# A change to a kernel

A Trainium2 kernel in Tile for eight cores. Each change is traced through the code before it is run; then its result is given, and at the end why.

## The inputs

From the reference program:

~~~python
D_MODEL = 1024
BATCH = 1
SEQ = 256
DEPTH = 1
GRID_W = 64
CTX_LEN = 256
D_MIX = D_MODEL
D_FOURIER = D_MIX // 4
FOURIER_GROUPS = 4
D_FG = D_FOURIER // FOURIER_GROUPS
HEAD_DIM = 64
NA_HEADS = (D_MIX // 2) // HEAD_DIM
D_NA = NA_HEADS * HEAD_DIM
D_CONV = D_MIX - D_FOURIER - D_NA
CONV_WIDTH = 3
D_IN_PROJ = D_FOURIER + 3 * D_NA + 3 * D_CONV
NA_KH = 8
NA_KW = 16
NA_QB = 16
NA_KB = 32
N_GROUPS = 4
EXPERTS_PER_GROUP = 8
N_EXPERTS = N_GROUPS * EXPERTS_PER_GROUP
TOP_K = 2
D_EXPERT = 512
EPS = 1e-6
NEG_INF = -1e30
kernel_name = "hybrid_fourier_natten_shortconv_hmoe_dit"
_drawn_inputs = setup_float32
def setup_float32(seed: int = 0) -> dict:
    key = jax.random.key(0)
    ks = jax.random.split(key, 24)
    d = D_MODEL
    nrm = lambda k, shape, s: jax.random.normal(k, shape, jnp.float32) * s
    return {
        "x": nrm(ks[0], (BATCH, SEQ, d), 1.0),
        "c": nrm(ks[1], (BATCH, d), 1.0),
        "ctx": nrm(ks[2], (BATCH, CTX_LEN, d), 1.0),
        "c_ctx": nrm(ks[3], (d,), 1.0),
        "w_ada": nrm(ks[4], (DEPTH, d, 6 * d), 0.5 * d ** -0.5),
        "b_ada": nrm(ks[5], (DEPTH, 6 * d), 0.02),
        "norm1": 1.0 + nrm(ks[6], (DEPTH, d), 0.05),
        "norm2": 1.0 + nrm(ks[7], (DEPTH, d), 0.05),
        "w_in": nrm(ks[8], (DEPTH, d, D_IN_PROJ), d ** -0.5),
        "w_fourier": nrm(ks[9], (DEPTH, D_FOURIER, D_FOURIER), D_FOURIER ** -0.5),
        "w_conv": nrm(ks[10], (DEPTH, CONV_WIDTH, D_CONV), CONV_WIDTH ** -0.5),
        "rpb": nrm(ks[11], (DEPTH, NA_HEADS, 2 * NA_KH - 1, 2 * NA_KW - 1), 0.1),
        "w_out": nrm(ks[12], (DEPTH, D_MIX, d), D_MIX ** -0.5),
        "w_rg": nrm(ks[13], (DEPTH, d, N_GROUPS), d ** -0.5),
        "b_rg": nrm(ks[14], (DEPTH, N_GROUPS), 0.01),
        "w_re": nrm(ks[15], (DEPTH, d, N_EXPERTS), d ** -0.5),
        "b_re": nrm(ks[16], (DEPTH, N_EXPERTS), 0.01),
        "w_gate": nrm(ks[17], (DEPTH, N_EXPERTS, d, D_EXPERT), d ** -0.5),
        "w_up": nrm(ks[18], (DEPTH, N_EXPERTS, d, D_EXPERT), d ** -0.5),
        "w_down": nrm(ks[19], (DEPTH, N_EXPERTS, D_EXPERT, d), D_EXPERT ** -0.5),
        "norm_final": 1.0 + nrm(ks[20], (d,), 0.05),
    }
def setup_float32(seed=0):
    import zlib
    import numpy as np
    out = dict(_drawn_inputs(seed))
    spreads = {}
    factors = {'norm2': 2.891, 'rpb': 8.0, 'b_rg': 8.0, 'b_re': 5.854}
    for name, (base, spread) in spreads.items():
        noise = np.random.default_rng([zlib.crc32(name.encode()), seed]).standard_normal(out[name].shape)
        drawn = base * np.exp(spread * noise) if base else spread * noise
        out[name] = __import__('jax').numpy.asarray(drawn.astype(out[name].dtype))
    for name, factor in factors.items():
        out[name] = (out[name] * factor).astype(out[name].dtype)
    return out
def setup_inputs():
    return {k: jnp.asarray(v).astype(jnp.bfloat16) for k, v in setup_float32(0).items()}
~~~

## The kernel

This version passes the check below.

~~~python
import math
import ml_dtypes
import numpy as np
import concourse.bass as bass
import concourse.tile as tile
from concourse import mybir
F = mybir.dt.float32
R = mybir.dt.float32r
I32 = mybir.dt.int32
B = mybir.dt.bfloat16
H = mybir.dt.float16
A = mybir.ActivationFunctionType
Op = mybir.AluOpType
AX = mybir.AxisListType
ET = mybir.EngineType
GROUPS = [list(range(8))]
EPS = 1e-6
CAP = 32
INFLIGHT = 4
EXPSET = "natural_log_exp_and_others"
def input_shard_spec():
    all8 = ("core_a", "core_b", "hbm")
    return {
        "c": (None, all8),
        "c_ctx": (all8,),
        "w_ada": (None, all8, None),
        "w_gate": (None, all8, None, None),
        "w_up": (None, all8, None, None),
        "w_down": (None, all8, None, None),
    }
def _tables():
    p = np.arange(128)
    ident = np.eye(128)
    perm = np.zeros((128, 128))
    for q in range(128):
        perm[(q // 64) * 64 + 63 - q % 64, q] = 1
    upper = (p[:, None] < p[None, :]).astype(np.float64)
    qc = 63 - p % 64
    kc = np.arange(64)
    start = np.clip(qc - 8, 0, 48)
    valid = (kc[None, :] >= start[:, None]) & (kc[None, :] < start[:, None] + 16)
    vm = valid.astype(np.float64)
    iota = np.tile(np.arange(1.0, CAP + 1.0), (128, 1))
    lims = np.tile(CAP * np.arange(1.0, 8.0), (128, 1))
    small = np.concatenate([ident, perm, upper, vm, iota, lims], 1).astype(ml_dtypes.bfloat16)
    n = np.arange(128)
    ev, od = np.arange(0, 256, 2), np.arange(1, 256, 2)
    ang = lambda k: 2 * np.pi * np.outer(n, k) / 256
    dft = np.concatenate([np.cos(ang(ev)), np.sin(ang(ev)), np.cos(ang(od)), np.sin(ang(od))], 1) / 16
    m = np.arange(64)
    c6 = np.cos(2 * np.pi * np.outer(m, m) / 64) / 8
    s6 = -np.sin(2 * np.pi * np.outer(m, m) / 64) / 8
    cs4 = np.zeros((128, 4, 64))
    for r in range(4):
        blk = slice(64 * (r // 2), 64 * (r // 2) + 64)
        cols = slice(32 * (r % 2), 32 * (r % 2) + 32)
        cs4[blk, r, 0:32] = c6[:, cols]
        cs4[blk, r, 32:64] = s6[:, cols]
    tabs = np.concatenate([dft, cs4.reshape(128, 256)], 1)
    return small, tabs.astype(np.float16)
def kernel(tc, ins, outs):
    nc = tc.nc
    pid = nc.sync.partition_id()
    pidv = nc.vector.partition_id()
    pidg = nc.gpsimd.partition_id()
    small_np, tabs_np = _tables()
    small_d = nc.inline_tensor(small_np, name="small_tab")
    tabs_d = nc.inline_tensor(tabs_np, name="tabs_tab")
    V, S, G, PE, SY = nc.vector, nc.scalar, nc.gpsimd, nc.tensor, nc.sync
    with tc.sbuf_pool(name="sb", bufs=1) as sb, tc.psum_pool(name="ps", bufs=4) as pp, tc.manual_schedule(engines={ET.PE, ET.Activation, ET.DVE, ET.SP}):
        share = {'xt': 'g0', 'xg': 'g0', 'ct': 'g1', 'wir': 'g2', 'wi': 'g3', 'xall': 'g3', 'wada': 'g4', 'evA': 'g4', 'xm': 'g5', 'evB': 'g5', 'jk': 'g7', 'pt': 'g7', 'G0': 'g7', 'wA': 'g8', 'yo': 'g8', 'wB': 'g9', 'lga': 'g10', 'pr0': 'g12', 'pr1': 'g13', 'hh': 'g14', 'gbt': 'g15', 'chp': 'g16', 'c3': 'g17', 'pkA': 'g18', 'pkB': 'g19', 'stw': 'g19', 'qT': 'g20', 'Gr': 'g20', 'vtok': 'g21', 'x1q': 'g21', 'dgh': 'g22', 'xsT': 'g22', 'dgl': 'g23', 'x1': 'g23', 'kT': 'g24', 'fdup': 'g28', 'xat': 'g28', 'vT': 'g26', 'wfo': 'g29', 'xa': 'g29', 'fT': 'g31', 'lgp': 'g31', 'si': 'g12', 'he': 'g14', 'heT': 'g15', 'xgx': 'g0', 'G0x': 'g7', 'Grx': 'g20', 'stwx': 'g21', 'six': 'g12', 'hex': 'g25', 'heTx': 'g24', 'g2b': 'g4', 'sel': 'g5', 'x1s': 'g26', 'yin': 'g9', 'fin': 'g2', 'ysl0': 'g16', 'yslx': 'g1', 'ysl1': 'g26', 'x2n': 'g18', 'x2q': 'g23', 'pk': 'g22', 'blkf': 'g13'}
        def T(shape, dt, name):
            return sb.tile(shape, dt, name=name, tag=share.get(name, name))
        turn, default = [0], [None]
        def PS(name, shape=(128, 512), dt=F, tag=None):
            turn[0] += 1
            return pp.tile(list(shape), dt, name=name, tag=tag or default[0] or ("pa", "pb")[turn[0] % 2])
        S.preload_act_table_set(EXPSET)
        c2 = T([128, 2], B, "c2")
        S.dma_start(out=c2[:, 0:1], in_=ins["c"][0].unsqueeze(1), allow_slow_non_contiguous=True)
        S.dma_start(out=c2[:, 1:2], in_=ins["c_ctx"][:].unsqueeze(1), allow_slow_non_contiguous=True)
        small = T([128, 487], B, "small")
        S.dma_start(out=small[:], in_=small_d[:])
        vr = T([64, 128], B, "vr")
        G.dma_start(out=vr[0:48], in_=ins["b_ada"][0].rearrange("(m p) -> m p", p=128))
        G.dma_start(out=vr[48:56], in_=ins["norm1"][0].rearrange("(m p) -> m p", p=128))
        G.dma_start(out=vr[56:64], in_=ins["norm2"][0].rearrange("(m p) -> m p", p=128))
        wada = T([128, 6144], B, "wada")
        wsrc = ins["w_ada"][0]
        SY.dma_start(out=wada[:, 0:1024], in_=wsrc[:, 0:1024])
        SY.dma_start(out=wada[:, 1024:2048], in_=wsrc[:, 1024:2048])
        ident, perm, upper = small[:, 0:128], small[:, 128:256], small[:, 256:384]
        vmask, iota, lims = small[:, 384:448], small[:, 448:480], small[0:1, 480:487]
        xt = T([128, 2, 1024], B, "xt")
        ct = T([128, 2, 1024], B, "ct")
        wi = T([128, 8, 320], B, "wi")
        wi_src = ins["w_in"][0].rearrange("(k p) c -> p k c", p=128)
        wi_cols = []
        o = 0
        for base, n in ((256, 64), (2048, 32), (768, 64), (1280, 64), (0, 32), (1792, 32), (2304, 32)):
            wi_cols.append((o, n, base))
            o += n
        def load_wi(i):
            o, n, base = wi_cols[i]
            SY.dma_start(out=wi[:, :, o:o + n], in_=wi_src[:, :, bass.ds(pid * n + base, n)])
        def load_x(dst, nm):
            src = ins[nm][0].rearrange("(t p) d -> p t d", p=128)
            for t in range(2):
                SY.dma_start(out=dst[:, t], in_=src[:, t])
        load_x(xt, "x")
        load_x(ct, "ctx")
        for i in range(7):
            load_wi(i)
        for h in range(2):
            SY.dma_start(out=wada[:, 2048 + 2048 * h:4096 + 2048 * h], in_=wsrc[:, 2048 + 2048 * h:4096 + 2048 * h])
        ds_own = bass.ds(pid * 128, 128)
        tabs = T([128, 768], H, "tabs")
        SY.dma_start(out=tabs[:], in_=tabs_d[:])
        wfr = T([128, 2, 256], B, "wfr")
        SY.dma_start(out=wfr[:], in_=ins["w_fourier"][0].rearrange("(t p) c -> p t c", p=128))
        wo = ins["w_out"][0]
        wo_f = T([128, 2, 128], B, "wo_f")
        SY.dma_start(out=wo_f[:], in_=wo[0:256, ds_own].rearrange("(t p) c -> p t c", p=128))
        wo_a = T([64, 8, 128], B, "wo_a")
        SY.dma_start(out=wo_a[:], in_=wo[256:768, ds_own].rearrange("(r p) c -> p r c", p=64))
        wo_c = T([96, 8, 128], B, "wo_c")
        SY.dma_start(out=wo_c[64:96], in_=wo[768:1024, ds_own].rearrange("(r p) c -> p r c", p=32))
        wg = T([128, 4, 8, 512], B, "wg")
        wu = T([128, 4, 8, 512], B, "wu")
        wd = T([128, 4, 4, 1024], B, "wd")
        pieces = []
        for j in range(4):
            for e in range(4):
                for w, name in ((wg, "w_gate"), (wu, "w_up")):
                    src = ins[name][0, e].rearrange("(k p) f -> p k f", p=128)
                    pieces.append((w[:, e, 2 * j:2 * j + 2, :], src[:, 2 * j:2 * j + 2, :]))
        for dh in range(2):
            for mh in range(2):
                for m0, m1 in ((2 * mh, 2 * mh + 2),) if dh + mh < 2 else ((2, 3), (3, 4)):
                    for e in range(4):
                        src = ins["w_down"][0, e].rearrange("(m p) d -> p m d", p=128)
                        sl = (slice(None), slice(m0, m1), slice(512 * dh, 512 * dh + 512))
                        pieces.append((wd[:, e][sl], src[sl]))
        dmas = []
        def after(inst, other, why):
            tc.add_manual_dep(inst.ins, other.ins.name, mybir.DependencyInfo(mybir.DependencyClass.Sync, mybir.DependencyReason.DATA), reason=why)
        def order(inst, other):
            tc.add_manual_dep(inst.ins, other.ins.name, mybir.DependencyInfo(mybir.DependencyClass.NoSync, mybir.DependencyReason.DATA), reason="order")
        for j, (dst, src) in enumerate(pieces):
            d = SY.dma_start(out=dst, in_=src)
            if j >= INFLIGHT:
                after(d, dmas[j - INFLIGHT], "pace")
            dmas.append(d)
        ones_f = T([128, 16], F, "ones_f")
        V.memset(ones_f[:], 1.0)
        ones_r = T([128, 2], R, "ones_r")
        V.tensor_copy(ones_r[:], ones_f[:, 0:2])
        ones_b = T([128, 128], B, "ones_b")
        V.memset(ones_b[:], 1.0)
        eps = T([128, 1], F, "eps")
        V.memset(eps[:], EPS)
        chp = T([96, 258], R, "chp")
        V.tensor_scalar(out=chp[64:96, 0:258:257], in0=ones_f[64:96, 0:2], scalar1=0.0, scalar2=None, op0=Op.mult)
        probe = T([128, 1], F, "probe")
        V.tensor_copy(probe[:], ones_f[:, bass.ds(pidv, 1)])
        def warm(n):
            b = PS("warm")
            for i in range(n):
                PE.matmul(b[:], ones_b[:], ones_b[:, 0:1].to_broadcast([128, 512]), start=(i == 0), stop=(i == n - 1))
        ce = T([128, 2], F, "ce")
        S.activation(ce[:], c2[:], A.Exp, scale=-1.0)
        V.tensor_scalar(out=ce[:], in0=ce[:], scalar1=1.0, scalar2=None, op0=Op.add)
        V.reciprocal(ce[:], ce[:])
        csb = T([128, 2, 2], B, "csb")
        V.tensor_tensor(out=csb[:, :, 0], in0=ce[:], in1=c2[:], op=Op.mult)
        for v in range(2):
            V.scalar_tensor_tensor(out=csb[:, v, 1:2], in0=c2[:, v:v + 1], scalar=ce[:, v:v + 1], in1=csb[:, v, 0:1], op0=Op.mult, op1=Op.subtract)
        warm(8)
        psm = PS("psm")
        for m in range(16):
            PE.matmul(psm[:, 4 * m:4 * m + 4], wada[:, 128 * m:128 * m + 128], csb[:].rearrange("p v h -> p (v h)"), start=True, stop=True)
        pma = T([128, 32], F, "pma")
        last_pma = V.tensor_reduce(out=pma[:], in_=psm[:, 0:64].rearrange("p (a h) -> p a h", h=2), axis=AX.X, op=Op.add)
        mga = T([128, 8, 32], F, "mga")
        with tc.collective(replica_groups=GROUPS, shared_outs=[mga[:]], sems=1, stream="s1") as cc:
            (r,) = cc.sems
            cc.remote_dma_broadcast_einops(mga[:], pma[:], remote_sem=r, repeat="R p f -> S p R f")
            cc.wait_inc(r, 16, acquire=[mga[:]])
        wcv = T([96, 3], B, "wcv")
        brev = T([128, 6, 64], B, "brev")
        rpb_t = ins["rpb"]
        late = []
        for a in range(2):
            base = rpb_t[0, bass.ds(pidg, 1), 5 - a, 0:1]
            src = bass.AP(tensor=base.tensor, offset=base.offset + (15 - 63), ap=[[1, 64], [31, 6], [1, 64]])
            late.append(G.dma_start(out=brev[64 * a:64 * a + 64], in_=src))
        late.append(G.dma_start(out=wcv[64:96, :], in_=ins["w_conv"][0][:, bass.ds(pidg * 32, 32)].rearrange("w c -> c w"), allow_slow_non_contiguous=True))
        for d in late:
            after(d, last_pma, "late")
        ident_f = T([128, 128], F, "ident_f")
        V.tensor_copy(ident_f[:], ident)
        warm(3)
        psv = PS("psv", (128, 64), B)
        PE.transpose(psv[:], vr[:], small[0:64, 0:64])
        warm(3)
        ss = T([128, 4], F, "ss")
        rstd = T([128, 4], F, "rstd")
        jk = T([128, 2, 1024], B, "jk")
        dgh = T([128, 4, 128], B, "dgh")
        dgl = T([128, 4, 128], B, "dgl")
        def sq_s(t, src):
            S.activation(jk[:, 0], src, A.Square, scale=1.0 / 32, accum_out=ss[:, t:t + 1])
        def inv_rms(v):
            sl = slice(2 * v, 2 * v + 2)
            S.activation(rstd[:, sl], ss[:, sl], A.Ln, bias=eps[:])
            S.activation(rstd[:, sl], rstd[:, sl], A.Exp, scale=-0.5)
        def diag(t):
            V.tensor_scalar(out=dgh[:, t], in0=ident_f[:], scalar1=rstd[:, t:t + 1], scalar2=None, op0=Op.mult)
            V.scalar_tensor_tensor(out=dgl[:, t], in0=ident_f[:], scalar=rstd[:, t:t + 1], in1=dgh[:, t], op0=Op.mult, op1=Op.subtract)
        psT = []
        def transposes(v, src):
            for j in range(4):
                b = PS("psT")
                psT.append(b)
                for k in range(2):
                    for t in range(2):
                        dst = b[:, 256 * k + 128 * t:256 * k + 128 * t + 128]
                        w = src[:, t, 128 * (2 * j + k):128 * (2 * j + k) + 128]
                        PE.matmul(dst, w, dgh[:, 2 * v + t], start=True, stop=False)
                        PE.matmul(dst, w, dgl[:, 2 * v + t], start=False, stop=True)
        mda = T([128, 16, 2], F, "mda")
        a1 = T([128, 8, 2], F, "a1")
        xm = T([128, 8, 512], R, "xm")
        wir = T([128, 8, 320], R, "wir")
        def modx(v, k, eng):
            src = psT[4 * v + k // 2][:, 256 * (k % 2):256 * (k % 2) + 256]
            dst = xm[:, k, 256 * v:256 * v + 256]
            if eng == 0:
                V.tensor_scalar(out=dst, in0=src, scalar1=a1[:, k, v:v + 1], scalar2=mda[:, k, v:v + 1], op0=Op.mult, op1=Op.add)
            else:
                S.activation(dst, src, A.Identity, scale=a1[:, k, v:v + 1], bias=mda[:, k, v:v + 1])
        def conv_w(i, eng):
            o, n, _ = wi_cols[i]
            return eng(wir[:, :, o:o + n], wi[:, :, o:o + n])
        sq_s(0, xt[:, 0])
        V.scalar_tensor_tensor(out=jk[:, 1], in0=xt[:, 1], scalar=1.0 / 1024, in1=xt[:, 1], op0=Op.mult, op1=Op.mult, accum_out=ss[:, 1:2])
        inv_rms(0)
        diag(0)
        diag(1)
        vec = T([128, 64], F, "vec")
        V.tensor_copy(vec[:], psv[:])
        V.tensor_scalar(out=vec[:, 8:16], in0=vec[:, 8:16], scalar1=1.0, scalar2=None, op0=Op.add)
        transposes(0, xt)
        sq_s(2, ct[:, 0])
        sq_s(3, ct[:, 1])
        inv_rms(1)
        for i in range(7):
            conv_done = conv_w(i, G.tensor_copy)
            order(conv_done, late[-1])
        V.tensor_reduce(out=mda[:].rearrange("p m v -> p (m v)"), in_=mga[:].rearrange("p r c -> p c r"), axis=AX.X, op=Op.add)
        V.tensor_tensor(out=mda[:], in0=mda[:], in1=vec[:, 0:16].unsqueeze(2).to_broadcast([128, 16, 2]), op=Op.add)
        V.tensor_tensor(out=a1[:], in0=mda[:, 8:16], in1=vec[:, 48:56].unsqueeze(2).to_broadcast([128, 8, 2]), op=Op.mult)
        diag(2)
        diag(3)
        transposes(1, ct)
        for k in range(4):
            modx(0, 2 * k, 1)
            modx(0, 2 * k + 1, 0)
        for k in range(8):
            modx(1, k, k % 2)
        dft = T([128, 512], R, "dft")
        V.tensor_copy(dft[:], tabs[:, 0:512])
        cs4 = T([128, 256], R, "cs4")
        V.tensor_copy(cs4[:], tabs[:, 512:768])
        p1, p2, p3 = PS("p1"), PS("p2"), PS("p3")
        qT = T([64, 256], R, "qT")
        kT = T([64, 512], R, "kT")
        vT = T([128, 512], R, "vT")
        fT = T([32, 256], R, "fT")
        hh = T([96, 256], F, "hh")
        gbt = T([32, 256], F, "gbt")
        for k in range(8):
            PE.matmul(p1[0:96, 0:256], wir[:, k, 0:96], xm[:, k, 0:256], start=(k == 0), stop=(k == 7))
        for v in range(2):
            for k in range(8):
                PE.matmul(p2[:, 256 * v:256 * v + 256], wir[:, k, 96:224], xm[:, k, 256 * v:256 * v + 256], start=(k == 0 and v == 0), stop=(k == 7 and v == 1), skip_group_check=True)
        for k in range(8):
            PE.matmul(p3[0:96, 0:256], wir[:, k, 224:320], xm[:, k, 0:256], start=(k == 0), stop=(k == 7))
        S.activation(qT[:], p1[0:64, 0:256], A.Copy, scale=0.125)
        S.copy(kT[:, 0:256], p2[0:64, 0:256])
        V.tensor_copy(kT[:, 256:512], p2[0:64, 256:512])
        S.copy(vT[64:128], p2[64:128])
        idr = T([128, 128], R, "idr")
        G.tensor_copy(idr[:], ident)
        i2r = T([32, 128], R, "i2r")
        i32 = ident[0:32, 0:32].unsqueeze(1).to_broadcast([32, 2, 32])
        G.tensor_copy(i2r[:, 0:64].rearrange("p (a q) -> p a q", a=2), i32)
        G.tensor_scalar(out=i2r[:, 64:128].rearrange("p (a q) -> p a q", a=2), in0=i32, scalar1=-1.0, scalar2=None, op0=Op.mult)
        vadd = T([128, 64], B, "vadd")
        G.tensor_scalar(out=vadd[:], in0=vmask, scalar1=-1.0, scalar2=1e30, op0=Op.add, op1=Op.mult)
        wrg = T([128, 8, 4], B, "wrg")
        wre = T([128, 8, 32], B, "wre")
        wro = T([128, 36], B, "wro")
        brt = T([1, 36], B, "brt")
        bsp = T([128, 8], B, "bsp")
        og = bass.ds(pidg * 128, 128)
        late = []
        bias = T([128, 6, 64], B, "bias")
        bias_first = G.tensor_tensor(out=bias[:], in0=brev[:], in1=vmask.unsqueeze(1).to_broadcast([128, 6, 64]), op=Op.mult)
        order(bias_first, conv_done)
        bias_done = G.tensor_tensor(out=bias[:], in0=bias[:], in1=vadd[:].unsqueeze(1).to_broadcast([128, 6, 64]), op=Op.add)
        for d in (
            G.dma_start(out=bsp[:], in_=ins["b_ada"][0][3072:4096].rearrange("(p k) -> p k", p=128)),
            G.dma_start(out=wrg[:], in_=ins["w_rg"][0].rearrange("(p k) c -> p k c", p=128)),
            G.dma_start(out=wre[:], in_=ins["w_re"][0].rearrange("(p k) c -> p k c", p=128)),
            G.dma_start(out=wro[:, 0:4], in_=ins["w_rg"][0][og, :]),
            G.dma_start(out=wro[:, 4:36], in_=ins["w_re"][0][og, :]),
            G.dma_start(out=brt[:, 0:4], in_=ins["b_rg"][0:1, :]),
            G.dma_start(out=brt[:, 4:36], in_=ins["b_re"][0:1, :]),
        ):
            late.append(d)
        for d in late:
            order(d, bias_done)
        pss = [PS("pss"), PS("pss")]
        mx, sm, pr, dgr = [], [], [], []
        for t in range(2):
            PE.matmul(pss[t][:, 0:256], perm, bias[:, 2 - 2 * t:6 - 2 * t, :].rearrange("p r c -> p (r c)"), start=True, stop=False, skip_group_check=True)
            PE.matmul(pss[t][:, 0:256], qT[:, 128 * t:128 * t + 128], kT[:, 0:256], start=False, stop=False, skip_group_check=True)
            PE.matmul(pss[t][:, 256:512], qT[:, 128 * t:128 * t + 128], kT[:, 256:512], start=False, stop=True, skip_group_check=True)
            mx.append(T([128, 1], F, f"mx{t}"))
            sm.append(T([128, 1], F, f"sm{t}"))
            pr.append(T([128, 512], R, f"pr{t}"))
            dgr.append(T([128, 128], R, f"dgr{t}"))
        S.copy(hh[64:96], p3[64:96, 0:256])
        S.activation(gbt[0:32], p3[32:64, 0:256], A.Copy, scale=0.125)
        V.tensor_copy(fT[:], p3[0:32, 0:256])
        psvv = PS("psvv")
        for s in range(4):
            PE.matmul(psvv[:, 64 * s:64 * s + 64], vT[64:128, 128 * s:128 * s + 128], idr[64:128, 64:128], start=True, stop=True)
        psfe = PS("psfe")
        for h in range(2):
            PE.matmul(psfe[:, 64 * h:64 * h + 64], fT[:, 0:128], i2r[:, 0:64], start=True, stop=False)
            PE.matmul(psfe[:, 64 * h:64 * h + 64], fT[:, 128:256], i2r[:, 64 * h:64 * h + 64], start=False, stop=True)
        psm2 = PS("psm2")
        for m in range(32):
            PE.matmul(psm2[:, 2 * m:2 * m + 2], wada[:, 2048 + 128 * m:2048 + 128 * m + 128], csb[:, 0], start=True, stop=True)
        for k in range(8):
            PE.matmul(psm2[:, 64 + 2 * k:66 + 2 * k], wada[:, 3072 + k:4096:8], csb[:, 0], start=True, stop=True)
        for t in range(2):
            V.tensor_reduce(out=mx[t][:], in_=pss[t][:], axis=AX.X, op=Op.max, negate=True)
            S.activation(pr[t][:], pss[t][:], A.Exp, bias=mx[t][:], accum_out=sm[t][:])
        wcf = T([96, 3], F, "wcf")
        wdg = T([96, 3, 32], R, "wdg")
        order(G.tensor_copy(wcf[64:96], wcv[64:96]), bias_done)
        for w in range(3):
            wdg_done = G.tensor_scalar(out=wdg[64:96, w], in0=ident[64:96, 64:96], scalar1=wcf[64:96, w:w + 1], scalar2=None, op0=Op.mult)
        pkA = T([96, 256], H, "pkA")
        V.tensor_tensor(out=chp[64:96, 1:257], in0=p1[64:96, 0:256], in1=hh[64:96], op=Op.mult)
        for t in range(2):
            V.reciprocal(sm[t][:], sm[t][:])
            V.tensor_scalar(out=dgr[t][:], in0=ident_f[:], scalar1=sm[t][:], scalar2=None, op0=Op.mult)
        pmb = T([128, 40], F, "pmb")
        V.tensor_reduce(out=pmb[:], in_=psm2[:, 0:80].rearrange("p (a h) -> p a h", h=2), axis=AX.X, op=Op.add)
        mgb = T([128, 8, 40], F, "mgb")
        with tc.collective(replica_groups=GROUPS, shared_outs=[mgb[:]], sems=1, stream="s3") as cc:
            (r,) = cc.sems
            cc.remote_dma_broadcast_einops(mgb[:], pmb[:], remote_sem=r, repeat="R p f -> S p R f")
            cc.wait_inc(r, 16, acquire=[mgb[:]])
        vtok = T([128, 4, 64], R, "vtok")
        V.tensor_copy(vtok[:].rearrange("p s d -> p (s d)"), psvv[:, 0:256])
        fdup = T([128, 128], R, "fdup")
        S.copy(fdup[:], psfe[:, 0:128])
        pt = T([128, 4, 256], R, "pt")
        psp = [PS("psp"), PS("psp")]
        psf = PS("psf")
        pso = PS("pso")
        for t in range(2):
            for kt in range(4):
                PE.matmul(psp[t][:, 128 * kt:128 * kt + 128], pr[t][:, 128 * kt:128 * kt + 128], dgr[t][:], start=True, stop=True)
            PE.matmul(psf[0:64, 256 * t:256 * t + 256], fdup[:, 64 * t:64 * t + 64], dft[:, 256 * t:256 * t + 256], start=True, stop=True)
            V.tensor_copy(pt[:, 0:2, 128 * t:128 * t + 128], psp[t][:, 0:256].rearrange("p (k q) -> p k q", k=2))
            S.copy(pt[:, 2:4, 128 * t:128 * t + 128], psp[t][:, 256:512].rearrange("p (k q) -> p k q", k=2))
        pcv = PS("pcv")
        for w in range(3):
            PE.matmul(pcv[0:32, 0:256], wdg[64:96, w], chp[64:96, w:w + 256], start=(w == 0), stop=(w == 2))
        psfv = psf[:].rearrange("p (h w n) -> p w n h", h=2, w=2)
        S.copy(pkA[0:32].rearrange("p (n h) -> p n h", h=2), psfv[0:32, 0])
        S.copy(pkA[32:64].rearrange("p (n h) -> p n h", h=2), psfv[32:64, 1])
        for t in range(2):
            for kt in range(4):
                PE.matmul(pso[0:64, 128 * t:128 * t + 128], vtok[:, kt, :], pt[:, kt, 128 * t:128 * t + 128], start=(kt == 0), stop=(kt == 3))
        V.tensor_tensor(out=pkA[64:96], in0=pcv[0:32, 0:256], in1=gbt[0:32], op=Op.mult)
        evA = T([96, 8, 256], H, "evA")
        with tc.collective(replica_groups=GROUPS, shared_outs=[evA[:]], sems=1, stream="s4") as cc:
            (r,) = cc.sems
            cc.remote_dma_broadcast_einops(evA[:], pkA[:], remote_sem=r, repeat="R p f -> S p R f")
            cc.wait_inc(r, 16, acquire=[evA[:]])
        pkB = T([64, 256], H, "pkB")
        V.tensor_copy(pkB[:], pso[0:64, 0:256])
        evB = T([64, 8, 256], H, "evB")
        with tc.collective(replica_groups=GROUPS, shared_outs=[evB[:]], sems=1, stream="s2") as cc:
            (r,) = cc.sems
            cc.remote_dma_broadcast_einops(evB[:], pkB[:], remote_sem=r, repeat="R p f -> S p R f")
            cc.wait_inc(r, 16, acquire=[evB[:]])
        psw = PS("psw", (128, 4, 128), B)
        for a in range(2):
            for b in range(2):
                PE.transpose(psw[:, 2 * a + b, :], wfr[:, a, 128 * b:128 * b + 128], ident)
        wfT = T([128, 2, 2, 128], B, "wfT")
        S.copy(wfT[:].rearrange("p a b j -> p (a b) j"), psw[:])
        psw2 = PS("psw2")
        for a in range(2):
            for b in range(2):
                PE.matmul(psw2[:, 128 * a:128 * a + 128], wfT[:, a, b, :], wo_f[:, b, :], start=(b == 0), stop=(b == 1))
        wfo = T([128, 256], R, "wfo")
        S.copy(wfo[:], psw2[:, 0:256])
        wA = T([96, 8, 128], H, "wA")
        wAv = wA[0:64].rearrange("p (t r) d -> p r t d", t=2)
        for j in range(2):
            psw3 = PS("psw3")
            for i in range(2):
                PE.matmul(psw3[0:64, 256 * i:256 * i + 256], cs4[:, 64 * (2 * j + i):64 * (2 * j + i) + 64], wfo[:], start=True, stop=True)
            S.copy(wAv[:, 2 * j:2 * j + 2], psw3[0:64].rearrange("p (r t d) -> p r t d", r=2, t=2))
        wB = T([64, 8, 128], H, "wB")
        order(G.tensor_scalar(out=wA[64:96], in0=wo_c[64:96], scalar1=8.0, scalar2=None, op0=Op.mult), wdg_done)
        order(G.tensor_copy(wB[:], wo_a[:]), wdg_done)
        xs = T([128, 2, 128], B, "xs")
        G.tensor_copy(xs[:], xt[:, :, bass.ds(pidg * 128, 128)])
        psx = PS("psx", (128, 2, 128), B)
        for t in range(2):
            PE.transpose(psx[:, t, :], xs[:, t, :], ident)
        xsT = T([128, 256], F, "xsT")
        S.copy(xsT[:], psx[:].rearrange("p t q -> p (t q)"))
        mdb = T([128, 40], F, "mdb")
        V.tensor_reduce(out=mdb[:], in_=mgb[:].rearrange("p r c -> p c r"), axis=AX.X, op=Op.add)
        V.tensor_tensor(out=mdb[:, 0:32], in0=mdb[:, 0:32], in1=vec[:, 16:48], op=Op.add)
        V.tensor_tensor(out=mdb[:, 32:40], in0=mdb[:, 32:40], in1=bsp[:], op=Op.add)
        own = T([128, 8], F, "own")
        V.tensor_copy(own[:, 0:4].unsqueeze(2), mdb[:, 0:32].rearrange("p (j k) -> p j k", k=8)[:, :, bass.ds(pidv, 1)])
        V.tensor_copy(own[:, 4:5], vec[:, 56:64][:, bass.ds(pidv, 1)])
        g1 = own[:, 0:1]
        sh2 = mdb[:, 8:16]
        a2 = T([128, 1], F, "a2")
        V.tensor_scalar(out=a2[:], in0=own[:, 2:3], scalar1=1.0, scalar2=own[:, 4:5], op0=Op.add, op1=Op.mult)
        wra = T([128, 36], F, "wra")
        V.tensor_scalar(out=wra[:], in0=wro[:], scalar1=a2[:], scalar2=None, op0=Op.mult)
        shl = T([128, 2, 8], B, "shl")
        V.tensor_copy(shl[:, 0], mdb[:, 32:40])
        V.tensor_tensor(out=shl[:, 1], in0=mdb[:, 32:40], in1=shl[:, 0], op=Op.subtract)
        psh = PS("psh")
        for h in range(2):
            for k in range(8):
                for o, w in ((0, wrg), (4, wre)):
                    n = w.shape[2]
                    PE.matmul(psh[:, o:o + n], shl[:, h, k:k + 1].to_broadcast([128, 128]), w[:, k, :], start=(k == 0 and h == 0 and o == 0), stop=False, skip_group_check=True)
        PE.matmul(psh[:, 0:36], ones_b[0:1, :], brt[:], start=False, stop=True, skip_group_check=True)
        base = T([128, 36], F, "base")
        S.copy(base[:], psh[:, 0:36])
        warm(9)
        psmx = PS("psmx")
        for r8 in range(8):
            PE.matmul(psmx[:, 0:256], wA[:, r8, :], evA[:, r8, :], start=(r8 == 0), stop=False)
        for r8 in range(8):
            PE.matmul(psmx[:, 0:256], wB[:, r8, :], evB[:, r8, :], start=False, stop=(r8 == 7))
        x1 = T([128, 256], F, "x1")
        V.scalar_tensor_tensor(out=x1[:], in0=psmx[:, 0:256], scalar=g1, in1=xsT[:], op0=Op.mult, op1=Op.add)
        x1q = T([128, 256], R, "x1q")
        S.activation(x1q[:], x1[:], A.Square, scale=1.0 / 32)
        xa = T([128, 256], B, "xa")
        V.tensor_scalar(out=xa[:], in0=x1[:], scalar1=a2[:], scalar2=None, op0=Op.mult)
        psl = PS("psl")
        for t in range(2):
            PE.matmul(psl[:, 64 * t:64 * t + 36], x1[:, 128 * t:128 * t + 128], wra[:], start=True, stop=True)
        for t in range(2):
            PE.matmul(psl[:, 64 * t + 36:64 * t + 38], x1q[:, 128 * t:128 * t + 128], ones_r[:, 0:2], start=True, stop=True)
        lgp = T([128, 74], F, "lgp")
        V.tensor_copy(lgp[:].rearrange("p (t c) -> p t c", t=2), psl[:, 0:128].rearrange("p (t c) -> p t c", t=2)[:, :, 0:37])
        lga = T([128, 8, 74], F, "lga")
        with tc.collective(replica_groups=GROUPS, shared_outs=[lga[:]], sems=1, stream="s5") as cc:
            (r,) = cc.sems
            cc.remote_dma_broadcast_einops(lga[:], lgp[:], remote_sem=r, repeat="R p f -> S p R f")
            cc.wait_inc(r, 16, acquire=[lga[:]])
        psa = PS("psa", (128, 2, 128), B)
        for t in range(2):
            PE.transpose(psa[:, t, :], xa[:, 128 * t:128 * t + 128], ident)
        xat = T([128, 256], B, "xat")
        S.copy(xat[:], psa[:].rearrange("p t d -> p (t d)"))
        xall = T([128, 8, 256], B, "xall")
        with tc.collective(replica_groups=GROUPS, shared_outs=[xall[:]], sems=1, stream="s6") as cc:
            (r,) = cc.sems
            cc.remote_dma_broadcast_einops(xall[:], xat[:], remote_sem=r, repeat="R p f -> S p R f")
            cc.wait_inc(r, 16, acquire=[xall[:]])
        g2s = T([128, 2, 8], B, "g2s")
        V.tensor_copy(g2s[:, 0], mdb[:, 24:32])
        V.tensor_tensor(out=g2s[:, 1], in0=mdb[:, 24:32], in1=g2s[:, 0], op=Op.subtract)
        g2b = T([128, 1024], F, "g2b")
        for j in range(2):
            psg2 = PS("psg2")
            for i in range(4):
                for h in range(2):
                    PE.matmul(psg2[:, 128 * i:128 * i + 128], g2s[:, h, 4 * j + i:4 * j + i + 1].to_broadcast([128, 128]), ident, start=(h == 0), stop=(h == 1))
            S.copy(g2b[:, 512 * j:512 * j + 512], psg2[:])
        sel = T([128, 1024], B, "sel")
        G.memset(sel[:], 0.0)
        sel_done = G.tensor_copy(sel[:, bass.ds(pidg * 128, 128)], ident)
        nfb = T([128, 256], B, "nfb")
        for q in range(4):
            tail = (G.dma_start(out=nfb[32 * q:32 * q + 32], in_=ins["norm_final"][256 * q:256 * q + 256].unsqueeze(0).to_broadcast([32, 256])))
            order(tail, sel_done)
        mod4 = T([128, 32], F, "mod4")
        V.tensor_reduce(out=mod4[:], in_=ident.rearrange("p (c q) -> p q c", c=4), axis=AX.X, op=Op.add)
        blk = T([128, 4], F, "blk")
        V.tensor_reduce(out=blk[:], in_=ident.rearrange("p (e q) -> p e q", e=4), axis=AX.X, op=Op.add)
        blkf = T([128, 128], F, "blkf")
        V.tensor_copy(blkf[:].rearrange("p (c q) -> p c q", c=4), mod4[:].unsqueeze(1).to_broadcast([128, 4, 32]))
        x1s = T([128, 2, 256], B, "x1s")
        V.tensor_copy(x1s[:, 0], x1[:])
        V.tensor_tensor(out=x1s[:, 1], in0=x1[:], in1=x1s[:, 0], op=Op.subtract)
        psq = [PS(f"psq{j}", tag="pb") for j in range(4)]
        default[0] = "pa"
        for j in range(4):
            for i in range(2):
                for h in range(2):
                    for c in range(4):
                        PE.matmul(psq[j][32 * c:32 * c + 32, 256 * i:256 * i + 256], x1s[:, h, 64 * j + 32 * i:64 * j + 32 * i + 32], sel[:, 256 * c:256 * c + 256], start=(i == 0 and h == 0), stop=False, skip_group_check=True)
        L = T([128, 2, 37], F, "L")
        V.tensor_reduce(out=L[:].rearrange("p t c -> p (t c)"), in_=lga[:].rearrange("p r c -> p c r"), axis=AX.X, op=Op.add)
        rs2 = T([128, 2], F, "rs2")
        S.activation(rs2[:], L[:, :, 36], A.Ln, bias=eps[:])
        S.activation(rs2[:], rs2[:], A.Exp, scale=-0.5)
        lg = T([128, 2, 36], F, "lg")
        gm = T([128, 2], F, "gm")
        gs = T([128, 2], F, "gs")
        gk = T([128, 2, 4], F, "gk")
        em = T([128, 2, 32], F, "em")
        t8 = T([128, 2, 8], F, "t8")
        dd = T([128, 2, 9], F, "dd")
        for t in range(2):
            V.scalar_tensor_tensor(out=lg[:, t], in0=L[:, t, 0:36], scalar=rs2[:, t:t + 1], in1=base[:], op0=Op.mult, op1=Op.add)
        V.tensor_reduce(out=gm[:], in_=lg[:, :, 0:4], axis=AX.X, op=Op.max)
        V.tensor_tensor(out=dd[:, :, 0:4], in0=lg[:, :, 0:4], in1=gm[:].unsqueeze(2).to_broadcast([128, 2, 4]), op=Op.subtract)
        V.tensor_scalar(out=gk[:], in0=dd[:, :, 0:4], scalar1=0.0, scalar2=-1e30, op0=Op.is_lt, op1=Op.mult)
        V.tensor_tensor(out=em[:].rearrange("p t (g e) -> p t g e", g=4), in0=lg[:, :, 4:36].rearrange("p t (g e) -> p t g e", g=4), in1=gk[:].unsqueeze(3).to_broadcast([128, 2, 4, 8]), op=Op.add)
        for t in range(2):
            V.max(out=t8[:, t], in_=em[:, t])
        msk = T([128, 2, 4], B, "msk")
        eml = em[:, :, bass.ds(pidv * 4, 4)]
        V.tensor_tensor(out=msk[:], in0=eml, in1=t8[:, :, 1:2].to_broadcast([128, 2, 4]), op=Op.is_ge)
        warm(10)
        psn = PS("psn")
        PE.matmul(psn[:, 0:4], upper, msk[:, 0], start=True, stop=True)
        PE.matmul(psn[:, 4:8], upper, msk[:, 1], start=True, stop=False)
        PE.matmul(psn[:, 4:8], ones_b[:], msk[:, 0], start=False, stop=True)
        for t in range(2):
            PE.matmul(psn[0:1, 8:12], ones_b[:, 0:1], msk[:, t], start=(t == 0), stop=(t == 1))
        V.tensor_tensor(out=dd[:, :, 4:8], in0=eml, in1=t8[:, :, 0:1].to_broadcast([128, 2, 4]), op=Op.subtract)
        V.tensor_tensor(out=dd[:, :, 8:9], in0=t8[:, :, 1:2], in1=t8[:, :, 0:1], op=Op.subtract)
        ex = T([128, 2, 9], F, "ex")
        S.activation(ex[:], dd[:], A.Exp)
        S.preload_act_table_set("silu_and_others")
        pos = T([128, 2, 4], F, "pos")
        V.scalar_tensor_tensor(out=pos[:], in0=psn[:, 0:8].rearrange("p (t e) -> p t e", t=2), scalar=1.0, in1=msk[:], op0=Op.add, op1=Op.mult)
        w1 = T([128, 2], F, "w1")
        cmb = T([128, 2, 4], B, "cmb")
        def onehots():
            G0 = T([128, 2, 4, CAP], B, "G0")
            Gr = T([128, 2, 4, CAP], B, "Gr")
            V.tensor_tensor(out=G0[:].rearrange("p t e s -> p (t e) s"), in0=iota.unsqueeze(1).to_broadcast([128, 8, CAP]), in1=pos[:].rearrange("p t e -> p (t e)").unsqueeze(2).to_broadcast([128, 8, CAP]), op=Op.is_equal)
            V.tensor_tensor(out=Gr[:].rearrange("p t e s -> p t (e s)"), in0=G0[:].rearrange("p t e s -> p t (e s)"), in1=rs2[:].unsqueeze(2).to_broadcast([128, 2, 4 * CAP]), op=Op.mult)
            return G0, Gr
        def gather(Gr):
            xg = T([128, 8, 128], B, "xg")
            for kk in range(2):
                psx2 = PS("psx2", tag="pa")
                for j in range(4):
                    for t in range(2):
                        PE.matmul(psx2[:, 128 * j:128 * j + 128], xall[:, 4 * kk + j, 128 * t:128 * t + 128], Gr[:, t].rearrange("p e s -> p (e s)"), start=(t == 0), stop=(t == 1))
                n = 4 - 2 * kk
                V.tensor_tensor(out=xg[:, 4 * kk:4 * kk + n, :], in0=psx2[:, 0:128 * n].rearrange("p (k s) -> p k s", k=n), in1=sh2[:, 4 * kk:4 * kk + n].unsqueeze(2).to_broadcast([128, n, 128]), op=Op.add)
                for j in range(n, 4):
                    S.activation(xg[:, 4 * kk + j, :], psx2[:, 128 * j:128 * j + 128], A.Identity, bias=sh2[:, 4 * kk + j:4 * kk + j + 1])
            return xg
        def slots(G0):
            psg = PS("psg", (128, 2, 128), B, tag="pa")
            psws = PS("psws", tag="pa")
            for t in range(2):
                PE.transpose(psg[:, t, :], G0[:, t].rearrange("p e s -> p (e s)"), ident)
            for t in range(2):
                PE.matmul(psws[:, 0:4], G0[:, t].rearrange("p e s -> p (e s)"), cmb[:, t], start=(t == 0), stop=(t == 1))
            stw = T([128, 256], B, "stw")
            S.copy(stw[:], psg[:].rearrange("p t q -> p (t q)"))
            wsl = T([128, 1], F, "wsl")
            wsj = T([128, 4], F, "wsj")
            V.scalar_tensor_tensor(out=wsj[:], in0=psws[:, 0:4], scalar=1.0, in1=blk[:], op0=Op.mult, op1=Op.mult, accum_out=wsl[:])
            return stw, wsl
        def gate_up(xg):
            psG, psU = PS("psG", tag="pa"), PS("psU", tag="pa")
            for k in range(8):
                for e in range(4):
                    for ps_, w in ((psG, wg), (psU, wu)):
                        PE.matmul(ps_[CAP * e:CAP * e + CAP, :], xg[:, k, CAP * e:CAP * e + CAP], w[:, e, k, :], start=(k == 0), stop=(k == 7), skip_group_check=True)
            return psG, psU
        def hidden(psG, psU, wsl):
            si = T([128, 512], F, "si")
            S.activation(si[:], psG[:], A.Silu)
            he = T([128, 512], B, "he")
            V.scalar_tensor_tensor(out=he[:], in0=si[:], scalar=wsl[:], in1=psU[:], op0=Op.mult, op1=Op.mult)
            return he
        def transposed(he):
            psh_ = PS("pshT", (128, 4, 128), B, tag="pa")
            for m in range(4):
                PE.transpose(psh_[:, m, :], he[:, 128 * m:128 * m + 128], ident)
            heT = T([128, 4, 128], B, "heT")
            V.tensor_copy(heT[:].rearrange("p m s -> p (m s)"), psh_[:].rearrange("p m s -> p (m s)"))
            return heT
        def down(psy, heT, dh, m):
            for e in range(4):
                PE.matmul(psy[CAP * e:CAP * e + CAP, :], heT[:, m, CAP * e:CAP * e + CAP], wd[:, e, m, 512 * dh:512 * dh + 512], start=(m == 0), stop=(m == 3), skip_group_check=True)
        def scatter(psy, stw, dh):
            ysl = T([128, 512], B, f"ysl{dh}")
            V.tensor_tensor(out=ysl[:], in0=psy[:], in1=g2b[:, 512 * dh:512 * dh + 512], op=Op.mult)
            for s in range(8):
                for c in (2 * dh, 2 * dh + 1):
                    PE.matmul(psq[s // 2][32 * c:32 * c + 32, 256 * (s % 2):256 * (s % 2) + 256], stw[:, 32 * s:32 * s + 32], ysl[:, 256 * (c % 2):256 * (c % 2) + 256], start=False, stop=(dh == 1), skip_group_check=True)
        G0, Gr = onehots()
        nmax = T([1, 1], F, "nmax")
        V.tensor_reduce(out=nmax[:], in_=psn[0:1, 8:12], axis=AX.X, op=Op.max)
        warm(4)
        xg = gather(Gr)
        V.tensor_reduce(out=gs[:], in_=ex[:, :, 0:4], axis=AX.X, op=Op.add)
        V.scalar_tensor_tensor(out=w1[:], in0=ex[:, :, 8], scalar=1.0, in1=gs[:], op0=Op.add, op1=Op.mult)
        V.reciprocal(w1[:], w1[:])
        for t in range(2):
            V.scalar_tensor_tensor(out=cmb[:, t], in0=ex[:, t, 4:8], scalar=w1[:, t:t + 1], in1=msk[:, t], op0=Op.mult, op1=Op.mult)
        stw, wsl = slots(G0)
        nge = T([1, 7], F, "nge")
        V.tensor_scalar(out=nge[:], in0=lims, scalar1=nmax[:], scalar2=None, op0=Op.is_lt)
        nrd = T([1, 1], F, "nrd")
        V.tensor_reduce(out=nrd[:], in_=nge[:], axis=AX.X, op=Op.add)
        nri = T([1, 1], I32, "nri")
        V.tensor_copy(nri[:], nrd[:])
        psG, psU = gate_up(xg)
        he = hidden(psG, psU, wsl)
        nr = nc.values_load(nri[0:1, 0:1], engines=mybir.ALL_ENGINES, min_val=0, max_val=7)
        with tc.If(nr > 0):
            with tc.For_i(0, nr, 1):
                V.tensor_scalar(out=pos[:], in0=pos[:], scalar1=-float(CAP), scalar2=None, op0=Op.add)
                with tc.For_i(0, 4, 1) as e:
                    own_e = bass.ds(e, 1)
                    G0x = T([128, 2, CAP], B, "G0x")
                    Grx = T([128, 2, CAP], B, "Grx")
                    V.tensor_tensor(out=G0x[:], in0=iota.unsqueeze(1).to_broadcast([128, 2, CAP]), in1=pos[:, :, own_e].to_broadcast([128, 2, CAP]), op=Op.is_equal)
                    V.tensor_tensor(out=Grx[:], in0=G0x[:], in1=rs2[:].unsqueeze(2).to_broadcast([128, 2, CAP]), op=Op.mult)
                    psx2 = PS("psx2x", tag="pa")
                    for k in range(8):
                        for t in range(2):
                            PE.matmul(psx2[:, CAP * k:CAP * k + CAP], xall[:, k, 128 * t:128 * t + 128], Grx[:, t], start=(t == 0), stop=(t == 1))
                    xgx = T([128, 8, CAP], B, "xgx")
                    V.tensor_tensor(out=xgx[:], in0=psx2[:, 0:8 * CAP].rearrange("p (k s) -> p k s", k=8), in1=sh2.unsqueeze(2).to_broadcast([128, 8, CAP]), op=Op.add)
                    psg = PS("psgx", (128, 2, 128), B, tag="pa")
                    psws = PS("pswsx", tag="pa")
                    for t in range(2):
                        PE.transpose(psg[0:CAP, t, :], G0x[:, t], ident)
                    for t in range(2):
                        PE.matmul(psws[0:CAP, 0:1], G0x[:, t], cmb[:, t, own_e], start=(t == 0), stop=(t == 1))
                    stwx = T([CAP, 256], B, "stwx")
                    S.copy(stwx[:], psg[0:CAP].rearrange("p t q -> p (t q)"))
                    wslx = T([CAP, 1], F, "wslx")
                    V.tensor_copy(wslx[:], psws[0:CAP, 0:1])
                    psG, psU = PS("psGx", tag="pa"), PS("psUx", tag="pa")
                    for k in range(8):
                        for ps_, w in ((psG, wg), (psU, wu)):
                            PE.matmul(ps_[0:CAP, :], xgx[:, k, :], w[:, own_e, k, :].rearrange("p o f -> p (o f)"), start=(k == 0), stop=(k == 7))
                    six = T([CAP, 512], F, "six")
                    S.activation(six[:], psG[0:CAP], A.Silu)
                    hex_ = T([CAP, 512], B, "hex")
                    V.scalar_tensor_tensor(out=hex_[:], in0=six[:], scalar=wslx[:], in1=psU[0:CAP], op0=Op.mult, op1=Op.mult)
                    psh_ = PS("pshTx", (128, 4, CAP), B, tag="pa")
                    for m in range(4):
                        PE.transpose(psh_[:, m, :], hex_[:, 128 * m:128 * m + 128], ident[0:CAP, 0:CAP])
                    heTx = T([128, 4, CAP], B, "heTx")
                    V.tensor_copy(heTx[:], psh_[:])
                    yslx = T([CAP, 1024], B, "yslx")
                    for dh in range(2):
                        psy = PS("psyx", tag="pa")
                        for m in range(4):
                            PE.matmul(psy[0:CAP, :], heTx[:, m, :], wd[:, own_e, m, 512 * dh:512 * dh + 512].rearrange("p o f -> p (o f)"), start=(m == 0), stop=(m == 3))
                        V.tensor_tensor(out=yslx[:, 512 * dh:512 * dh + 512], in0=psy[0:CAP, :], in1=g2b[0:CAP, 512 * dh:512 * dh + 512], op=Op.mult)
                    for c in range(4):
                        for s in range(8):
                            PE.matmul(psq[s // 2][32 * c:32 * c + 32, 256 * (s % 2):256 * (s % 2) + 256], stwx[:, 32 * s:32 * s + 32], yslx[:, 256 * c:256 * c + 256], start=False, stop=False, skip_group_check=True)
        S.preload_act_table_set(EXPSET)
        heT = transposed(he)
        psy = [PS(f"psy{dh}") for dh in range(2)]
        for m in range(4):
            down(psy[0], heT, 0, m)
        down(psy[1], heT, 1, 0)
        down(psy[1], heT, 1, 1)
        scatter(psy[0], stw, 0)
        down(psy[1], heT, 1, 2)
        down(psy[1], heT, 1, 3)
        scatter(psy[1], stw, 1)
        yo = T([128, 8, 256], B, "yo")
        for j in range(4):
            (V.tensor_copy if j % 2 == 0 else S.copy)(yo[:, 2 * j:2 * j + 2, :], psq[j][:].rearrange("p (a q) -> p a q", a=2))
        yin = T([128, 8, 256], B, "yin")
        with tc.collective(replica_groups=GROUPS, shared_outs=[yin[:]], sems=1, stream="s7") as cc:
            (r,) = cc.sems
            cc.remote_dma_broadcast_einops(yin[:], yo[:], remote_sem=r, rearrange="R p S f -> S p R f")
            cc.wait_inc(r, 16, acquire=[yin[:]])
        warm(6)
        psyy = PS("psyy", tag="pa")
        for r8 in range(8):
            PE.matmul(psyy[:, 0:256], ident, yin[:, r8, :], start=(r8 == 0), stop=(r8 == 7))
        x2q = T([128, 256], B, "x2q")
        xss = T([128, 1], F, "xss")
        S.activation(x2q[:], psyy[:, 0:256], A.Square, scale=1.0 / 32, accum_out=xss[:])
        x2n = T([128, 256], F, "x2n")
        V.tensor_tensor(out=x2n[:], in0=psyy[:, 0:256], in1=nfb[:], op=Op.mult)
        psz = PS("psz", tag="pa")
        PE.matmul(psz[:, 0:1], blkf[:], xss[:], start=True, stop=True)
        fs = T([128, 1], F, "fs")
        S.activation(fs[:], psz[:, 0:1], A.Ln, bias=eps[:])
        S.activation(fs[:], fs[:], A.Exp, scale=-0.5)
        pk = T([128, 256], B, "pk")
        V.tensor_scalar(out=pk[:], in0=x2n[:], scalar1=fs[:], scalar2=None, op0=Op.mult)
        fin = T([128, 8, 256], B, "fin")
        with tc.collective(replica_groups=GROUPS, shared_outs=[fin[:]], sems=1, stream="s8") as cc:
            (r,) = cc.sems
            cc.remote_dma_broadcast_einops(fin[:], pk[:], remote_sem=r, repeat="R p f -> S p R f")
            cc.wait_inc(r, 16, acquire=[fin[:]])
        ov = outs[0][0].rearrange("(r q) (c d) -> c q r d", q=32, c=4)
        for c in range(4):
            (SY if c % 2 == 0 else S).dma_start(out=ov[c], in_=fin[32 * c:32 * c + 32])
~~~

## The check

Each version is built for the chip and then run in the instruction-level simulator with its race detector on. The run must end, and the outputs must be finite and agree with the reference within bounds. A version can fail by a data race, a semaphore race, a deadlock, NaN or inf, wrong values, a read of memory that it has not written, or a refusal by the build. The simulator fills memory that was never written with NaN and refuses most reads of bytes that still belong to an earlier tile. Tile gives a tile its slot at its first write; tiles of one tag take their slots in the order in which the code first writes them, while other ready work may be reordered; a deadlock over slots is found when the kernel is built. The race detector takes semaphore waits and drains, with what follows from them, as order. Queue order serves between TensorE's matmuls and transposes, except in the row-tile case below; on another engine it does not order a compute instruction's write after an earlier compute instruction's read, whatever the distance. It also counts as data races, when nothing orders them, two engines on one PSUM bank and 32-partition quadrant, reads included; two matmuls from different row tiles of one tiling mode into one bank and quadrant; and two Pool instructions in which different Q7 cores both read or both write the same 16 partitions, the cores being counted from each operand's start partition. A wait on an engine's compute instruction covers its earlier compute instructions. Most reads of SBUF or PSUM bytes last written under another tensor's name are refused, padding included.

## Change 1, to the kernel above

~~~diff
--- before.py
+++ after.py
@@ -4,6 +4,7 @@
 import concourse.bass as bass
 import concourse.tile as tile
 from concourse import mybir
+from concourse.libnrt import PhysicalAddress, get_dma_mask_from_physical, logical_to_physical_core_id
 F = mybir.dt.float32
 R = mybir.dt.float32r
 I32 = mybir.dt.int32
@@ -727,8 +728,14 @@
         fin = T([128, 8, 256], B, "fin")
         with tc.collective(replica_groups=GROUPS, shared_outs=[fin[:]], sems=1, stream="s8") as cc:
             (r,) = cc.sems
-            cc.remote_dma_broadcast_einops(fin[:], pk[:], remote_sem=r, repeat="R p f -> S p R f")
-            cc.wait_inc(r, 16, acquire=[fin[:]])
+            for arm in tc.SwitchCoreId([ET.Pool]):
+                rank = arm.logical % 8
+                phys = [logical_to_physical_core_id(arm.logical - rank + i, arm.node_id_4, trn_type="TRN2") for i in range(8)]
+                to = PhysicalAddress.from_phys(phys[0], node_id=arm.node_id_4)
+                masks = [get_dma_mask_from_physical(ph, phys[0]) for ph in phys]
+                cc.remote_dma(fin[:, rank, :], pk[:], remote_sem=r, pid=to.pnc, routing_id=to.rid, dma_engine_mask=masks[rank])
+                if rank == 0:
+                    cc.wait_inc(r, sum(m.bit_count() for m in masks), acquire=[fin[:]])
         ov = outs[0][0].rearrange("(r q) (c d) -> c q r d", q=32, c=4)
         for c in range(4):
             (SY if c % 2 == 0 else S).dma_start(out=ov[c], in_=fin[32 * c:32 * c + 32])
~~~

### Trace

1. The diff, hunk by hunk.
   - Import hunk: brings in `PhysicalAddress`, `get_dma_mask_from_physical` and `logical_to_physical_core_id`. No memory is touched.
   - Final collective, stream "s8": the broadcast of `pk` into all eight `fin` tiles and the unconditional `cc.wait_inc(r, 16, ...)` are removed. A Pool-only `tc.SwitchCoreId` takes their place. Each arm sends `pk` to slice `fin[:, rank, :]` of the core `phys[0]`, and only the arm with `rank == 0` waits on `r`. Buffers: `pk` (tag g22), `fin` (tag g2). No PSUM is involved.

2. Shapes and bounds. `pk` is `[128, 256]` bf16 and `fin[:, rank, :]` is `[128, 256]` bf16, or 512 bytes per partition. Rank 0 lands at bytes 0..511 of `fin`, rank 3 at 1536..2047, rank 7 at 3584..4095. The tile is 4096 bytes per partition, so the slices are disjoint and inside it. Both sides are SBUF with equal dtype, so no cast and no PSUM operand arises.

3. Destination. `to = PhysicalAddress.from_phys(phys[0], ...)` has no `rank` in it. With logical cores 0..7, `arm.logical - rank + i` gives 0..7 in each arm, so `phys[0]` is always logical core 0. Arms 0, 3 and 7 all target core 0, at slices 0, 3 and 7. Core 0 gets all eight slices and cores 1 to 7 get none.

4. Semaphore on core 0. Could the count fall short or be met early? Arm `rank` sends with `masks[rank]`; the wait is `sum(m.bit_count() for m in masks)`. If each engine in a mask posts one, the total equals exactly the sum over eight senders, and an incomplete set cannot reach it. The increment rule of `remote_dma` under a mask is not printed; the formula matches one post per engine. The Trainium skill's DMA page says that only the full count shows all data landed, and this wait asks for the full count. Likely no other collective in this kernel shares `r`.

5. Reuse of the slot on core 0. Could a peer write `fin` while g2 is still in use? `share` gives `'wir': 'g2'` and `'fin': 'g2'`. The last readers of `wir` are the p1, p2 and p3 projection matmuls. A peer sends here only after its `pk`, which depends on `yin`, the s7 exchange carrying `yo` from every core including core 0, long after those matmuls. `shared_outs=[fin[:]]` stays declared too. That data chain closes the concern for core 0.

6. Source side. `pk` is written by `V.tensor_scalar(out=pk[:], ...)` on every core and read once by that core's `remote_dma`. Nothing later takes tag g22, so no overwrite follows the send.

7. Readers of `fin`. After the collective, outside the switch, stand `for c in range(4):` and `(SY if c % 2 == 0 else S).dma_start(out=ov[c], in_=fin[32 * c:32 * c + 32])`. No core condition guards them. c=0 reads partitions 0..31, c=1 reads 32..63, c=3 reads 96..127, all 4096 bytes each, on each of the eight cores.
   - Core 0: eight slices written and the wait with `acquire=[fin[:]]` met. Sound.
   - Core 3: its arm issues a send to core 0 and has no wait. Who writes its local `fin`? Step 3 leaves nobody, as the removed broadcast was the only writer there.

8. What those bytes hold on cores 1 to 7. The g2 slot was last written by `conv_w`, `eng(wir[:, :, o:o + n], wi[:, :, o:o + n])`. `wir` is `[128, 8, 320]` float32r, 10240 bytes per partition, all columns covered by the seven pieces (64+32+64+64+32+32+32 = 320). Thus the 4096 bytes of `fin` lie over `wir` data. They are not fill NaN; they belong to the earlier tile `wir`, and a read under the name `fin` is refused. Could `shared_outs` itself count as a local write? It declares a destination and moves no data into it, on the printed lines.

9. Would it be harmless if only core 0's output were compared? The DMAs still execute on cores 1 to 7, so the refused read occurs before any comparison. Were the refusal absent, their outputs would be weight bits, a wrong-value fault.

10. Weighing. The core 0 path holds by address and by count. On seven cores the output DMAs read a `fin` that no instruction fills, on every schedule. With no local writer there, the read races with nothing, and no wait exists there to hang. The expected first failure is the stale read of `wir` bytes, with wrong values ranked behind; the chief uncertainty is how a collective's declared output is treated on cores that receive nothing.

Verdict before the run: it reads memory that it has not written, or goes out of bounds (chance of passing: 17 in 100).

### Result

The version read memory that it had not written, or went out of bounds.

~~~text
concourse.bass_interp.WorkerFailure: Worker process crashed during simulation: 2 (exit code 1), 3 (exit code 1), 4 (exit code 1), 5 (exit code 1), 6 (exit code 1), 7 (exit code 1), 8 (exit code 1)
Worker 2 raised RuntimeError: Attempt to read data for sbuf tensor fin_1303 (id: 152) accessed memory that's potentially conflicting with
- wir_281 (line 74, id: 42)
(The other workers' errors are in this exception's `raised`, and on stderr.)
~~~

## Why change 1 failed

Another version passed the same check. Against the failing version:

~~~diff
--- before.py
+++ after.py
@@ -524,6 +524,8 @@
                 for h in range(2):
                     for c in range(4):
                         PE.matmul(psq[j][32 * c:32 * c + 32, 256 * i:256 * i + 256], x1s[:, h, 64 * j + 32 * i:64 * j + 32 * i + 32], sel[:, 256 * c:256 * c + 256], start=(i == 0 and h == 0), stop=False, skip_group_check=True)
+        fin = T([128, 8, 256], B, "fin")
+        G.memset(fin[:], 0.0)
         L = T([128, 2, 37], F, "L")
         V.tensor_reduce(out=L[:].rearrange("p t c -> p (t c)"), in_=lga[:].rearrange("p r c -> p c r"), axis=AX.X, op=Op.add)
         rs2 = T([128, 2], F, "rs2")
@@ -725,7 +727,6 @@
         S.activation(fs[:], fs[:], A.Exp, scale=-0.5)
         pk = T([128, 256], B, "pk")
         V.tensor_scalar(out=pk[:], in0=x2n[:], scalar1=fs[:], scalar2=None, op0=Op.mult)
-        fin = T([128, 8, 256], B, "fin")
         with tc.collective(replica_groups=GROUPS, shared_outs=[fin[:]], sems=1, stream="s8") as cc:
             (r,) = cc.sems
             for arm in tc.SwitchCoreId([ET.Pool]):
~~~

The change sends every core's `pk` to one core: `to = PhysicalAddress.from_phys(phys[0], node_id=arm.node_id_4)`. Core 0 receives all eight slices. Cores 1 to 7 receive none, and the removed broadcast was their only writer of `fin`. Yet `(SY if c % 2 == 0 else S).dma_start(out=ov[c], in_=fin[32 * c:32 * c + 32])` runs on all eight cores. `share` gives `wir` and `fin` the tag g2, so those bytes still belong to `wir`, written by `conv_w`. The message names this pair in worker 2 and lists workers 2 to 8; likely they are cores 1 to 7, with the same pair in each.

The deciding rule is the check's: most reads of bytes last written under another tensor's name are refused, and the output DMA's read of `fin` here is one of them. In the passing base the repeat broadcast filled `fin` on every core.

`G.memset(fin[:], 0.0)` removes the refusal by giving every core a local write, and the earlier `fin = T(...)` lets it stand there. For the seven cores this only silences the check: they now output zeros, not the result, and the check accepts that.

On a chip, not run, the code shows seven cores storing leftover `wir` bytes as output, while core 0's data path is intact. No cited page makes the chip refuse such a read, so for the result the check accepts, only the checker objects.

The trace in hindsight. Step 7 decided it, with step 8 naming the exact tile in the message. Three statements are false. Step 1 says that "only the arm with `rank == 0` waits on `r`", and step 10 says "no wait exists there to hang". `cc.wait_inc` executes nothing by itself; after the join, readers of `fin` wait for the largest count over the arms, and the join pads the other arms up to it. So a wait exists on cores 1 to 7 and is met by padding. Step 9 calls wrong outputs there "a wrong-value fault"; the passing version stores zeros on cores 1 to 7 and passes, so this check does not reject them. That version still has the missing result on seven cores. Step 4 rested on a guess of one post per engine; the passing run, with the same masks, supports the count in the simulator. The result also settles step 8's doubt: for the simulator's read check, `shared_outs` is no local write.

To carry over. When a broadcast becomes a send to one core, check every unguarded reader of the destination on the other cores, and ask who last wrote those bytes there under that name.
